# A change to a kernel

A Trainium2 kernel in raw Bass. Each change is traced through the code before it is run; then its result is given, and at the end why.

## The inputs

From the reference program:

~~~python
D_MODEL = 1024
BATCH = 1
SEQ = 1024
DEPTH = 1
DEC_BATCH = 8
DEC_SEQ = 8
PAST_LEN = 1024
PAGE_SIZE = 128
HEAD_DIM = 64
HEADS_PER_GROUP = 4
GROUPS = ((128, 1), (512, 4), (2048, 16))
N_GROUPS = 3
N_ATT_HEADS = N_GROUPS * HEADS_PER_GROUP
ATT_W = N_ATT_HEADS * HEAD_DIM
ATT_OUT_W = HEADS_PER_GROUP * HEAD_DIM
CONV_W = D_MODEL // 2
CONV_K = 3
D_FF = 4 * D_MODEL
N_BUCKETS = 32
MAX_DISTANCE = 2048
BLOCK = 128
EPS = 1e-6
SCALE = HEAD_DIM ** -0.5
SPLITS = (ATT_W, ATT_W, ATT_W, CONV_W, CONV_W, CONV_W, D_MODEL, D_MODEL)
PROJ_W = 3 * ATT_W + 3 * CONV_W + 2 * D_MODEL
kernel_name = "hybrid_dilated_attn_gated_conv_step"
_drawn_inputs = setup_inputs
def setup_inputs(seed: int = 0) -> dict:
    key = jax.random.key(seed)
    ks = jax.random.split(key, 20)
    f32 = jnp.float32
    n = lambda k, shape, s: jax.random.normal(k, shape, f32) * s
    wb = [min(win, PAST_LEN) for win, _ in GROUPS]
    return {
        "x_prompt": n(ks[0], (BATCH, SEQ, D_MODEL), 1.0),
        "x_sample": n(ks[1], (DEC_BATCH, DEC_SEQ, D_MODEL), 1.0),
        "cache_kv_g0": n(ks[2], (DEPTH, DEC_BATCH, wb[0], 2, HEADS_PER_GROUP, HEAD_DIM), 1.0),
        "cache_kv_g1": n(ks[3], (DEPTH, DEC_BATCH, wb[1], 2, HEADS_PER_GROUP, HEAD_DIM), 1.0),
        "cache_kv_g2": n(ks[4], (DEPTH, DEC_BATCH, wb[2], 2, HEADS_PER_GROUP, HEAD_DIM), 1.0),
        "state_conv": n(ks[5], (DEPTH, DEC_BATCH, CONV_K - 1, CONV_W), 1.0),
        "w_in": n(ks[6], (DEPTH, D_MODEL, PROJ_W), D_MODEL ** -0.5),
        "w_att_out": n(ks[7], (DEPTH, ATT_OUT_W, D_MODEL), ATT_OUT_W ** -0.5),
        "w_conv_out": n(ks[8], (DEPTH, CONV_W, D_MODEL), CONV_W ** -0.5),
        "w_o": n(ks[9], (DEPTH, D_MODEL, D_MODEL), D_MODEL ** -0.5),
        "conv_w": n(ks[10], (DEPTH, CONV_K, CONV_W), CONV_K ** -0.5),
        "conv_b": n(ks[11], (DEPTH, CONV_W), 0.02),
        "rel_bias": n(ks[12], (N_BUCKETS, N_ATT_HEADS), 0.5),
        "norm_mix": 1.0 + n(ks[13], (DEPTH, D_MODEL), 0.05),
        "norm_mlp": 1.0 + n(ks[14], (DEPTH, D_MODEL), 0.05),
        "w_ff1": n(ks[15], (DEPTH, D_MODEL, D_FF), D_MODEL ** -0.5),
        "w_ff2": n(ks[16], (DEPTH, D_FF, D_MODEL), D_FF ** -0.5),
        "norm_final": 1.0 + n(ks[17], (D_MODEL,), 0.05),
    }
def setup_inputs(seed=0):
    import zlib
    import numpy as np
    out = dict(_drawn_inputs(seed))
    spreads = {}
    factors = {'conv_b': 5.296}
    for name, (base, spread) in spreads.items():
        noise = np.random.default_rng([zlib.crc32(name.encode()), seed]).standard_normal(out[name].shape)
        drawn = base * np.exp(spread * noise) if base else spread * noise
        out[name] = __import__('jax').numpy.asarray(drawn.astype(out[name].dtype))
    for name, factor in factors.items():
        out[name] = (out[name] * factor).astype(out[name].dtype)
    return out
~~~

## The kernel

This version passes the check below. Parts that the changes do not touch are left out, as marked.

~~~python
from contextlib import ExitStack
import numpy as np
import concourse.bass as bass
from concourse import mybir
F32 = mybir.dt.float32
F32R = mybir.dt.float32r
ACT = mybir.ActivationFunctionType
ALU = mybir.AluOpType
AX_X = mybir.AxisListType.X
ds = bass.ds
P = 128
D = 1024
KD = D // P
# ... lines 14 to 16 left out
TOK = SEQ + SAMP
# ... lines 18 to 25 left out
N_BUCKETS, MAX_DISTANCE = 32, 2048
EPS = 1e-6
SCALE = HD ** -0.5
NEG = -1e30
HUGE = 3e38
CH = ((0, 352), (352, 368), (720, 368))
TABLE = 384
WARM = (28, 2)
# ... lines 34 to 40 stand in the diff
    large = exact + (np.log(np.maximum(n, 1) / exact) / np.log(MAX_DISTANCE / exact)
                     * (N_BUCKETS - exact)).astype(np.int32)
    return np.where(n < exact, n, np.minimum(large, N_BUCKETS - 1))
def bias_selector():
    sel = np.zeros((N_BUCKETS + 1, NG, TABLE), np.float32)
    for g, (win, dil) in enumerate(GROUPS):
        for w in range(TABLE):
            rel = DIAG0 - w
# ... lines 49 to 65 left out
class Step:
    def __init__(self, c, *terms):
        self.c, self.terms, self.p = c, terms, c % 2
        self.s, self.before = c, c // 2
        for factor, reg in terms:
            self.s = reg * factor + self.s
            self.before = reg * (factor // 2) + self.before
    def __add__(self, n):
        return Step(self.c + n, *self.terms)
def flat(ap):
    return ap.rearrange("p o t -> p (o t)")
def above_zero(value):
    return not isinstance(value, int) or value > 0
def wait_apart(eng, tab_in, *waits):
    values = [v if isinstance(v, int) else eng.compute_val(v) for _, v in waits]
    eng.wait_ge(tab_in, 16 * 6)
    for (sem, _), value in zip(waits, values):
        if above_zero(value):
            eng.wait_ge(sem, value)
def build(nc, x_p, x_s, ckv, state, w_in, w_att, w_conv, w_o, conv_w, conv_b, rel_bias, g_mix,
# ... lines 86 to 88 left out
    at = lambda name, shape, off, dt=F32: nc.alloc_sbuf_tensor_at(name, list(shape), dt, offset=base + off)
    RA, RB, RC, RW, RD = 0, 69632, 139264, 174080, 198656
    xhi = at("xhi", [P, KD, TOK], RA, F32R)
    xlo = at("xlo", [P, KD, TOK], RA + 34816, F32R)
    mhi = at("mhi", [P, KD, TOK], RA, F32R)
    mlo = at("mlo", [P, KD, TOK], RA + 34816, F32R)
    fhi = at("fhi", [P, KD, TOK], RA, F32R)
    flo = at("flo", [P, KD, TOK], RA + 34816, F32R)
# ... lines 97 to 108 left out
    ident = at("ident", [P, P], RD)
    cT = at("cT", [P, FC * 20], RD + 512)
    g2c = at("g2c", [P, KD], RD + 832)
    ssq = at("ssq", [P, 16], RD + 864)
    rst = at("rst", [P, 5, 16], RD + 928)
    st = [at(f"st{p}", [P, 16], RD + 1248 + 64 * p) for p in range(2)]
    stT = [at(f"stT{p}", [16, P], RD + 1376 + 512 * p) for p in range(2)]
    us = at("us", [P, NB_S, T_S + 2], RD + 2400)
    csb = at("csb", [P, FC, 18], RD + 2720)
    bias_s = at("bias_s", [32, 1176], RD + 3008)
    cst = at("cst", [18, CONV_W], RD + 7712)
    cO = at("cO", [P, 2, NG, P], RD + 7712)
    cC = at("cC", [P, 2, NG, P], RD + 10784)
    sm = at("sm", [32, 16], RD + 13856)
    ones = at("ones", [P, P], RD + 7712)
    ssqa = at("ssqa", [P, TOK], RD + 8224)
    sq2 = at("sq2", [P, TOK], RD + 3008)
    r2b = at("r2b", [P, TOK], RD + 3008)
    xt = at("xt", [P, TILES, D], RB)
    gb = at("gb", [P, D], RB + 36864)
    junk = at("junk", [P, D], RB + 40960)
    stg = [at(f"stg{p}", [P, TOK], RB + 45056 + 4352 * p) for p in range(2)]
    tm = [at(f"tm{p}", [P, TILES, P], RB + 53760 + 4608 * p) for p in range(2)]
    qT = [at(f"qT{p}", [HD, SEQ], RB + 4096 * p) for p in range(2)]
    kT = [at(f"kT{p}", [HD, SEQ], RB + 8192 + 4096 * p) for p in range(2)]
    vU = [at(f"vU{p}", [P, 8, HD], RB + 16384 + 2048 * p) for p in range(2)]
    bU = [at(f"bU{p}", [P, 2 * P], RB + 20480 + 1024 * p) for p in range(2)]
    pS = at("pS", [P, 8, 2 * P], RB + 22528)
    pT = at("pT", [P, 16 * P], RB + 30720)
    oS = [at(f"oS{p}", [HD, SEQ], RB + 38912 + 4096 * p) for p in range(2)]
    U = at("U", [P, FC, TOK], RB + 47104)
    z = at("z", [P, TOK], RB + 64512)
    kvc = at("kvc", [P, TILES, 2 * GW], RB)
    kTs = at("kTs", [P, 2, TILES * P], RB + 18432)
    cf = at("cf", [32, 18, P], RB + 52224)
    xs = at("xs", [32, 1176], RB + 27648)
    pTs = at("pTs", [P, 320], RB + 32384)
    qbd = at("qbd", [P, 6, 32], RB + 33664)
    kst = at("kst", [P, 6, T_S], RB + 34432)
    vn = at("vn", [NG * T_S, GW], RB + 34624)
    osn = at("osn", [32, GW], RB + 35648)
    sg = at("sg", [P, TOK], RB + 36864)
    ats = at("ats", [P, 2, SAMP], RB + 41216)
    cS = at("cS", [P, 2, P], RB + 41728)
    bb = at("bb", [P, TOK], RB + 47104)
    athi = at("athi", [P, 2, TOK], RB + 52224, F32R)
# ... lines 155 to 162 stand in the diff
    acc = at("acc", [P, 368], RD + 7712)
    yT = at("yT", [P, KD, TOK], RB)
    sqf = [at(f"sqf{p}", [P, TOK], RB + 34816 + 4352 * p) for p in range(2)]
    ssf = at("ssf", [P, TOK], RB + 43520)
    yt = [at(f"yt{p}", [P, D], RB + 47872 + 4096 * p) for p in range(3)]
    one = at("one", [P, 1], RD + 2720)
    gfc = at("gfc", [P, KD], RD + 2752)
    bank = [es.enter_context(nc.psum_tensor(f"bank{i}", [P, 512], F32)) for i in range(8)]
    scratch = lambda name, shape: nc.dram_tensor(name, shape, F32, kind="Internal").ap()
# ... lines 172 to 179 left out
    d_m = scratch("d_m", [KD, P, TOK])
    def sem(name):
        return es.enter_context(nc.semaphore(name))
    w_raw = [sem("weights_in0"), sem("weights_in1")]
    w_hi, w_lo, ready = sem("weights_hi"), sem("weights_lo"), sem("chunk_ready")
    taken = [sem(f"chunk{c}_taken") for c in range(3)]
    id_in, tab_in, gb_in, x_in = sem("identity_in"), sem("tables_in"), sem("g_mix_in"), [sem(f"x_in{t}") for t in range(TILES)]
    relb_one, ssq_one, toe_neg, sbias_neg = sem("mask_row_set"), sem("ssq_set"), sem("toeplitz_masked"), sem("sample_bias_masked")
    bt_pe, bt_a, bt_st, const_d = sem("table_multiplied"), sem("table_copied"), sem("table_stored"), sem("constants_copied")
    toe_in, toe_st, sb_in = sem("toeplitz_in"), sem("toeplitz_stored"), sem("sample_bias_in")
    x_sq, rs_d, rs_a = sem("x_squares"), sem("rstd_by_dve"), sem("rstd_root")
    x_scaled, x_pe, x_hi, x_lo = sem("x_scaled"), sem("x_turned"), sem("x_hi"), sem("x_lo")
    stg_a = sem("stage_prompt_tail")
    stg_st = [sem("stage_stored0"), sem("stage_stored1")]
    tm_pe, tm_a, tm_d = sem("token_major_turned"), sem("token_major_by_act"), sem("token_major_by_dve")
    tm_st = [sem("token_major_stored0"), sem("token_major_stored1")]
    u_in = [sem("unit_in0"), sem("unit_in1")]
    s_pe, s_d, s_a = sem("scores"), sem("scores_biased"), sem("scores_exp")
    pt_pe, pt_a, pt_d = sem("probs_turned"), sem("probs_by_act"), sem("probs_by_dve")
    pv_pe, o_a, o_d = sem("values"), sem("out_by_act"), sem("out_by_dve")
    o_st = [sem("out_stored0"), sem("out_stored1")]
    cs_d, cs_pe, cs_ev, cs_st = sem("state_gathered"), sem("state_turned"), sem("state_copied"), sem("state_stored")
    z_a, z_d, b_hi, b_lo = sem("z_first_term"), sem("z_terms"), sem("b_hi"), sem("b_lo")
    cf_in, cf_d, cf_a, cf_st = sem("stats_in"), sem("coef_by_dve"), sem("coef_exp"), sem("coef_stored")
    q_zero, k_in, q_in, v_in = sem("q_zeroed"), sem("sample_keys_in"), sem("sample_queries_in"), sem("sample_values_in")
    kt_pe, kt_a, kt_d = sem("keys_turned"), sem("keys_by_act"), sem("keys_by_dve")
    xq_pe, xq_d, xq_a, rl_d = sem("sample_scores"), sem("sample_biased"), sem("sample_exp"), sem("sample_sums")
# ... lines 207 to 215 stand in the diff
    gf_in, one_p, yT_d, sqf_a, ssf_p = sem("g_final_in"), sem("one_set"), sem("y_weighted"), sem("y_squares"), sem("y_squares_added")
    yn_pe, yn_d, yr_a = sem("y_norms"), sem("y_rstd"), sem("y_root")
    yt_pe, yt_a, yt_d = sem("y_turned"), sem("y_normed_by_act"), sem("y_normed_by_dve")
    y_st = [sem(f"y_stored{i}") for i in range(3)]
    block = es.enter_context(nc.Block())
    view = lambda w: w.rearrange("(k p) c -> p k c", p=P)
    W_IN, W_CONV, W_ATT, W_O, W_1 = (view(w) for w in (w_in, w_conv, w_att, w_o, w_ff1))
    W_2 = w_ff2.rearrange("(q k p) c -> q p k c", q=4, p=P)
# ... lines 224 to 231 left out
    def col(ap, h, n, lo, hi):
        return ap[:, h, lo:hi] if isinstance(h, int) else flat(ap[:, ds(h, 1), lo:hi])
    def stage_chunk(p, g, c):
        t0, n = CH[c]
        n = min(n, SEQ - t0)
        dil = GROUPS[g][1]
        if dil == 1:
            return stg[p][:, t0:t0 + n], bank[c][:, 0:n]
        return (stg[p][:, 0:SEQ].rearrange("p (r m) -> p m r", r=dil)[:, t0 // dil:(t0 + n) // dil, :],
# ... lines 241 to 257 left out
    def _(sp):
        def weights(src, nk, st_):
            if above_zero(st_.s - 1):
                sp.wait_ge(w_lo, st_.s - 1)
            sp.dma_start(wr[st_.p][:, 0:nk, :], src).then_inc(w_raw[st_.p], 16)
        for t in range(TILES):
# ... lines 264 to 267 left out
            if t in (2, 5):
                k = t // 5
                weights(W_IN[:, :, k * P:(k + 1) * P], KD, Step(k))
# ... lines 271 to 280 left out
        for k in range(2, 6):
            weights(W_IN[:, :, k * P:(k + 1) * P], KD, Step(k))
        with sp.Fori(0, 2) as i:
            for k in range(6):
                weights(W_IN[:, :, ds(i * ATT_W + (ATT_W + k * P), P)], KD, Step(6 + k, (6, i)))
        def unit_weights(g, i, p):
            weights(W_IN[:, :, ds(i * (2 * P) + (prompt_col[g] + p * P), P)], KD, Step(S_PROMPT + 4 * g + p, (2, i)))
# ... lines 288 to 319 left out
        def conv_weights(b):
            weights(W_CONV[:, :, ds(b * P, P)], FC, Step(S_SAMPLE, (2, b)))
        def gate_b_weights(b):
            weights(W_IN[:, :, ds(b * P + COL_GB, P)], KD, Step(S_SAMPLE + 1, (2, b)))
# ... lines 324 to 373 left out
        def sequence_loads(b):
# ... lines 375 to 382 left out
            if isinstance(b, int):
                sp.wait_ge(cf_d, 14)
                for g in range(NG):
                    sp.dma_start(d_c[g].rearrange("h t c -> (h t) c"), cf[:, 13 + g, :]).then_inc(cf_st, 16)
                sp.wait_ge(cf_st, 48)
            else:
                wait_apart(sp, tab_in, (cm_d, b * 3 - 3))
            combine_loads(b - 1)
        sequence_loads(1)
# ... lines 392 to 429 stand in the diff
        with nc.allow_non_contiguous_dma(reason="one column per 128 features"):
            sp.dma_start(gfc[:], g_fin.rearrange("(k p) -> p k", p=P)).then_inc(gf_in, 16)
        with sp.Fori(0, 4) as q:
            with sp.Fori(0, 4) as i:
                for p in range(2):
                    weights(W_1[:, :, ds(q * D + i * (2 * P) + p * P, P)], KD, Step(S_MLP + p, (16, q), (2, i)))
            with sp.Fori(0, 4) as i:
                for p in range(2):
                    weights(W_2[ds(q, 1)].rearrange("q p k c -> p (q k) c")[:, :, ds(i * (2 * P) + p * P, P)], KD,
                            Step(S_MLP + 8 + p, (16, q), (2, i)))
# ... lines 440 to 449 left out
    def _(pe):
        def chunk(st_, nk, c, hi, lo, tile_wait=None, k0=0, k1=None):
            if k0 == 0:
                if c == 0:
                    pe.wait_ge(w_lo, st_.s + 1)
                if above_zero(st_.s):
                    pe.wait_ge(taken[c], st_.s)
            t0, n = CH[c]
            for k in range(k0, k1 or nk):
                if tile_wait:
                    tile_wait(k)
                a, b = hi[:, k, t0:t0 + n], lo[:, k, t0:t0 + n]
                pe.matmul(bank[c][:, 0:n], wh[st_.p][:, k, :], a, start=(k == 0), stop=False)
                pe.matmul(bank[c][:, 0:n], wh[st_.p][:, k, :], b, start=False, stop=False)
                last = pe.matmul(bank[c][:, 0:n], wl[st_.p][:, k, :], a, start=False, stop=(k == nk - 1))
            if k1 in (None, nk):
                last.then_inc(ready, 1)
        def late(st_, hi, lo, split, ks):
            def tile(k):
                if k == 0:
                    pe.wait_ge(split, ks[0])
                if k in ks:
                    pe.wait_ge(split, k + 1)
            for c in range(3):
                chunk(st_, KD, c, hi, lo, tile if c == 0 else None, 0, ks[0])
            for c in range(3):
                chunk(st_, KD, c, hi, lo, tile if c == 0 else None, ks[0], KD)
# ... lines 477 to 497 left out
        def turn(kv, k, grp):
            if grp == 0:
                pe.wait_ge(stg_a, kv + 7)
                for c in range(3):
                    pe.wait_ge(taken[c], kv + 7)
# ... lines 503 to 608 left out
        def turn_keys(b, j):
# ... lines 610 to 612 left out
            for n, (hp, tile) in enumerate(KEYS[j]):
# ... lines 614 to 633 left out
        def turn_sample_probs(b):
            wait_apart(pe, tab_in, (kt_d, b * 4 + 2))
            pe.wait_ge(xq_a, b * 3 + 3)
            for n, c0 in enumerate([0] + [152 + P * m for m in range(8)]):
# ... lines 638 to 652 left out
        def sample(b):
            st0 = Step(S_SAMPLE, (2, b))
            if isinstance(b, int):
                for c in range(3):
                    chunk(st0, FC, c, bhi, blo)
                for j in range(5):
                    turn_keys(b, j)
            else:
                turn_keys(b, 0)
                turn_keys(b, 1)
                chunk(st0, FC, 0, bhi, blo)
# ... lines 664 to 666 left out
                chunk(st0, FC, 1, bhi, blo)
                turn_keys(b, 4)
                chunk(st0, FC, 2, bhi, blo)
            sample_scores(b)
            chunk(st0 + 1, KD, 0, xhi, xlo)
            chunk(st0 + 1, KD, 1, xhi, xlo)
            turn_sample_probs(b)
            chunk(st0 + 1, KD, 2, xhi, xlo)
            sample_values(b)
        pe.wait_ge(b_lo, 12)
        pe.wait_ge(pt_a, 36)
        pe.wait_ge(pt_d, 24)
        pe.wait_ge(o_a, 12)
        sample(0)
        with pe.Fori(1, NB_S) as b:
            sample(b)
# ... lines 683 to 689 stand in the diff
                pe.wait_ge(res_d, i * 6 + 3 * p)
                for t in range(TILES):
                    w = rows_of(t)
                    last = pe.transpose(bank[3 + t // 4][:, (t % 4) * P:(t % 4) * P + w], xp[p][0:w, t, :], ident[0:w, 0:w])
                    if t in (3, 7, 8):
# ... lines 695 to 706 stand in the diff
            for p in range(2):
                for c in range(3):
                    chunk(Step(S_OUT + p, (2, i)), KD, c, mhi, mlo)
        def quarter_up(q, first):
            with pe.Fori(first, 4) as i:
                for p in range(2):
                    for c in range(3):
                        chunk(Step(S_MLP + p, (16, q), (2, i)), KD, c, hhi, hlo)
        def quarter_down(q):
            with pe.Fori(0, 4) as i:
                for p in range(2):
                    for c in range(3):
# ... lines 719 to 723 left out
                        chunk(Step(S_MLP + 8 + p, (16, q), (2, i)), KD, c, fhi, flo,
                              quarter_split if p == 0 and c == 0 else None)
        late(Step(S_MLP), hhi, hlo, h_lo, (KD - 1,))
        for c in range(3):
            chunk(Step(S_MLP + 1), KD, c, hhi, hlo)
# ... lines 729 to 732 left out
        for c, (t0, n) in enumerate(CH):
            pe.matmul(bank[3 + c][:, 0:n], ones[:], ssqa[:, t0:t0 + n], start=True, stop=True).then_inc(n2_pe, 1)
# ... lines 735 to 744 left out
        for c in range(3):
            pe.wait_ge(taken[c], S_END)
        for t in range(TILES):
            w = rows_of(t)
            pe.wait_ge(yT_d, 3 * KD - 3 + sum((t * P + w) > t0 for t0, _ in CH))
# ... lines 750 to 763 left out
    def _(act):
        def split_hi(st_, nk):
            act.wait_ge(w_raw[st_.p], st_.before * 16 + 16)
            if above_zero(st_.s * 3 - 3):
                act.wait_ge(ready, st_.s * 3 - 3)
            act.activation(wh[st_.p][:, 0:nk, :], wr[st_.p][:, 0:nk, :], ACT.Copy).then_inc(w_hi, 1)
        def chunk_in(st_, c):
            act.wait_ge(ready, st_.s * 3 + (c + 1))
# ... lines 772 to 781 left out
        def split_x_hi(t):
            w = rows_of(t)
            for half in range(2):
                n = 2 * t + half
                act.wait_ge(x_pe, n + 1)
                act.activation(xhi[:, 4 * half:4 * half + 4, t * P:t * P + w],
                               bank[3 + n % 4][:].rearrange("p (k t) -> p k t", k=4)[:, :, 0:w], ACT.Copy).then_inc(x_hi, 1)
# ... lines 789 to 801 left out
        def token_major(kv, i, k):
            act.wait_ge(tm_pe, kv * 3 + 2)
            act.wait_ge(tm_st[k % 2], tm_before(k, i))
            act.activation(tm[k % 2][:, 4:8, :], bank[4][:].rearrange("p (i c) -> p i c", i=4), ACT.Copy).then_inc(tm_a, 1)
# ... lines 806 to 824 left out
        def qkv_step(st_, d_part, k, kv, i):
# ... lines 826 to 832 left out
            act.activation(*stage_chunk(p, g, 0), ACT.Copy).then_inc(taken[0], 1)
# ... lines 834 to 836 left out
            act.activation(*stage_chunk(p, g, 2), ACT.Copy).then_inc(stg_a, 1)
            act.activation(stg[p][:, SEQ:TOK], bank[2][:, SEQ - CH[2][0]:CH[2][1]], ACT.Copy).then_inc(taken[2], 1)
            act.wait_ge(stg_a, st_.s + 1)
            for c in range(3):
                act.wait_ge(taken[c], st_.s + 1)
# ... lines 842 to 864 left out
        def prompt_chunk(g, st_, f, c):
            t0, n = CH[c]
            if g == 0 and c != 1:
# ... lines 868 to 871 left out
                act.activation(col(U, f, FC, t0, t0 + n), bank[c][:, 0:n], ACT.Copy).then_inc(taken[c], 1)
            if g == 2:
                act.wait_ge(taken[c], st_.s + 1)
                act.activation(col(bhi, f, FC, t0, t0 + n), z[:, t0:t0 + n], ACT.Copy).then_inc(b_hi, 1)
        def probs_act(g, i, p, j):
# ... lines 877 to 879 left out
            act.activation(*probs_copy(g, j, bank[6 + (5 * p + j) % 2]), ACT.Copy).then_inc(pt_a, 1)
        for g in range(NG):
# ... lines 882 to 886 left out
            with act.Fori(0, 2) as i:
                for p in range(2):
# ... lines 889 to 910 left out
                    act.activation(*out_copy(g, p, 1), ACT.Copy).then_inc(o_a, 1)
                    act.wait_ge(pt_pe, i * 10 + (20 * g + 5 * p + 5))
                    act.activation(stT[p][:], bank[6 + (5 * p + 4) % 2][0:16, 0:P], ACT.Copy).then_inc(pt_a, 1)
# ... lines 914 to 918 left out
        def keys_act(b, j):
            act.wait_ge(kt_pe, b * 6 + (j + 1))
            if j < 4:
                c0 = P + 512 * (j % 2)
                act.activation(kTs[:, j // 2, c0:c0 + 512], bank[6][:], ACT.Copy).then_inc(kt_a, 1)
            else:
                act.activation(kTs[:, :, 0:P], bank[6][:, 0:256].rearrange("p (k c) -> p k c", k=2), ACT.Copy).then_inc(kt_a, 1)
# ... lines 926 to 929 left out
        def combined_hi(n):
            act.wait_ge(cf_st, 48)
            act.wait_ge(cm_d, n * 3 + 3)
            act.activation(athi[:, :, ds(n * P, P)], cS[:], ACT.Copy).then_inc(at_hi, 1)
        def sample_out(b):
            act.wait_ge(so_pe, b + 1)
            for h in range(NH):
                half, hp = 64 * (h % 2), h // 2
                act.activation(ats[half:half + 64, hp, ds(b * T_S, T_S)],
                               bank[4][half:half + 64, 32 * hp + 8 * h:32 * hp + 8 * h + 8], ACT.Copy).then_inc(ats_a, 1)
        def sample(b):
            st0 = Step(S_SAMPLE, (2, b))
            split_hi(st0 + 1, KD)
# ... lines 943 to 945 left out
            chunk_in(st0, 0)
            act.activation(bb[:, 0:352], bank[0][:, 0:352], ACT.Copy).then_inc(taken[0], 1)
# ... lines 948 to 951 left out
            chunk_in(st0, 2)
            act.activation(bb[:, 720:TOK], bank[2][:, 0:368], ACT.Copy).then_inc(taken[2], 1)
            split_hi(st0 + 2, KD)
            act.wait_ge(xq_d, b * 4 + 4)
            for k, (c0, w) in enumerate(((0, 152), (152, 512), (664, 512))):
# ... lines 957 to 963 left out
            for c, (t0, n) in enumerate(CH):
                chunk_in(st0 + 1, c)
                act.activation(sg[:, t0:t0 + n], bank[c][:, 0:n], ACT.Sigmoid).then_inc(taken[c], 1)
                if c == 0 and above_zero(b):
                    combined_hi(b - 1)
                if c == 2 and not above_zero(b):
                    coefficients_act()
            act.wait_ge(mb_d, b * 3 + 3)
            act.dma_start(d_m[ds(b, 1)].rearrange("o p t -> (o p) t"), bb[:]).then_inc(m_st, 16)
        sample(0)
# ... lines 974 to 981 stand in the diff
                act.wait_ge(ats_a, 32)
                act.activation(athi[:, :, SEQ:TOK], ats[:], ACT.Copy).then_inc(at_hi, 1)
            if p == 1:
                act.wait_ge(m_st, 16 * NB_S)
                act.wait_ge(at_lo, 9)
            for c, (t0, n) in enumerate(CH):
                chunk_in(st_, c)
# ... lines 989 to 1007 stand in the diff
                split_hi(st_ + 1, KD)
                for c in range(3):
                    act.wait_ge(taken[c], st_.s + 1)
                act.activation(col(hhi, j, KD, 0, TOK), col(x2, j, KD, 0, TOK), ACT.Copy, scale=g2c[:, ds(j, 1)]).then_inc(h_hi, 1)
                wait_apart(act, tab_in, (sqa_p, j))
                act.activation(sq2[:], col(x2, j, KD, 0, TOK), ACT.Square).then_inc(sq_a, 1)
        def up_act(q, i, p):
            st_ = Step(S_MLP + p, (16, q), (2, i))
            split_hi(st_ + 1, KD)
            for c, (t0, n) in enumerate(CH):
                e = q * 24 + (i * 6 + (3 * p + c))
                r = rel[(p + c) % 2]
                chunk_in(st_, c)
                act.wait_ge(f_lo, q * 24 + (i * 6 + max(3 * p + c - 1, 0)))
                act.activation(r[:, 0:n], bank[c][:, 0:n], ACT.Relu).then_inc(f_rel, 1)
                act.wait_ge(taken[c], st_.s + 1)
                act.activation(col(fhi, i * 2 + p, KD, t0, t0 + n), r[:, 0:n], ACT.Copy).then_inc(f_hi, 1)
        def down_act(q, i, p):
            split_hi(Step(S_MLP + 8 + p, (16, q), (2, i)) + 1, KD)
# ... lines 1027 to 1036 left out
        def squares(i, p):
            j = i * 2 + p
            if isinstance(i, int):
# ... lines 1040 to 1043 left out
            else:
                wait_apart(act, tab_in, (y_d, i * 6 + 3 * (3 * KD + p + 1)), (ssf_p, j - 1))
                act.activation(sqf[p][:], col(x2, j, KD, 0, TOK), ACT.Square).then_inc(sqf_a, 1)
# ... lines 1047 to 1059 left out
        for t in range(TILES):
# ... lines 1061 to 1064 left out
            act.activation(yt[t % 3][0:w, 0:512], bank[(2 * t) % 6][0:w, :], ACT.Copy,
                           scale=rst[0:w, 4, t:t + 1]).then_inc(yt_a, 1)
    @block.vector
    def _(dve):
        f32 = lambda ap: ap.bitcast(F32)
        def split_lo(st_, nk):
            dve.wait_ge(w_hi, st_.s + 1)
            dve.tensor_tensor(wl[st_.p][:, 0:nk, :], wr[st_.p][:, 0:nk, :], f32(wh[st_.p][:, 0:nk, :]),
                              ALU.subtract).then_inc(w_lo, 1)
        def chunk_in(st_, c):
            dve.wait_ge(ready, st_.s * 3 + (c + 1))
        def rstd(sem_d, base, sem_a, roots, sl):
# ... lines 1077 to 1080 left out
            dve.scalar_tensor_tensor(t, r, 1.0, r, ALU.mult, ALU.mult).then_inc(sem_d, 1)
            dve.wait_ge(sem_d, base + 2)
            dve.scalar_tensor_tensor(y, t, -0.5, v, ALU.mult, ALU.mult).then_inc(sem_d, 1)
            dve.wait_ge(sem_d, base + 3)
            dve.scalar_tensor_tensor(r, y, 1.5, r, ALU.add, ALU.mult).then_inc(sem_d, 1)
            dve.wait_ge(sem_d, base + 4)
        def rstd_x(n):
            dve.wait_ge(x_sq, 3 * n + 3)
            cut = slice(3 * n, 3 * n + 3)
            dve.tensor_scalar(rst[:, 0, cut], ssq[:, cut], 1.0 / D, EPS, ALU.mult, ALU.add).then_inc(rs_d, 1)
            rstd(rs_d, 5 * n + 1, rs_a, n + 1, (slice(None), cut))
        def scale_x(t):
            w = rows_of(t)
            dve.scalar_tensor_tensor(xt[0:w, t, :], xt[0:w, t, :], rst[0:w, 4, t:t + 1], gb[0:w, :],
                                     ALU.mult, ALU.mult).then_inc(x_scaled, 1)
        def split_x_lo(t):
            w = rows_of(t)
            for half in range(2):
# ... lines 1099 to 1101 left out
                dve.tensor_tensor(xlo[cut], bank[3 + n % 4][:].rearrange("p (k t) -> p k t", k=4)[:, :, 0:w],
                                  f32(xhi[cut]), ALU.subtract).then_inc(x_lo, 1)
# ... lines 1104 to 1123 left out
        def qkv_step(st_, k, kv, i):
# ... lines 1125 to 1133 left out
            dve.tensor_copy(*stage_chunk(p, g, 1)).then_inc(taken[1], 1)
# ... lines 1135 to 1147 left out
        def bias_scores(g, i, p, j):
# ... lines 1149 to 1152 left out
            for n in (2 * j, 2 * j + 1):
                lo = 0 if blocks(g)[n] else P
                c0 = (n % 2) * 256
                dve.tensor_tensor_reduce(pS[:, n, lo:2 * P], bank[3 + j % 2][:, c0 + lo:c0 + 256], bU[p][:, lo:2 * P],
                                         -SCALE, HUGE, ALU.add, ALU.min, st[p][:, n:n + 1]).then_inc(s_d, 1)
        def z_terms(f, i):
# ... lines 1159 to 1161 left out
            dve.tensor_copy(us[:, :, 2:2 + T_S], col(U, f, FC, SEQ, TOK).rearrange("p (b t) -> p b t", t=T_S)).then_inc(z_d, 1)
            zs = z[:, SEQ:TOK].rearrange("p (b t) -> p b t", t=T_S)
            dve.wait_ge(z_a, f + 1)
            for k in (1, 0):
                last(2 if k else 4)
                dve.scalar_tensor_tensor(z[:, 2 - k:SEQ], col(U, f, FC, 0, SEQ - 2 + k), w(k), z[:, 2 - k:SEQ],
                                         ALU.mult, ALU.add).then_inc(z_d, 1)
                dve.scalar_tensor_tensor(zs, us[:, :, k:k + T_S], w(k), zs, ALU.mult, ALU.add).then_inc(z_d, 1)
            last(6)
        def prompt_chunk(g, st_, f, c):
            t0, n = CH[c]
            if g == 0 and c == 1:
# ... lines 1174 to 1177 left out
                dve.tensor_copy(col(U, f, FC, t0, t0 + n), bank[c][:, 0:n]).then_inc(taken[c], 1)
            if g == 1:
                chunk_in(st_, c)
                u = col(U, f, FC, t0, t0 + n)
                dve.tensor_tensor(u, bank[c][:, 0:n], u, ALU.mult).then_inc(taken[c], 1)
            if g == 2:
                chunk_in(st_, c)
                dve.tensor_tensor(z[:, t0:t0 + n], bank[c][:, 0:n], z[:, t0:t0 + n], ALU.mult).then_inc(taken[c], 1)
                dve.wait_ge(b_hi, f * 3 + (c + 1))
                dve.tensor_tensor(col(blo, f, FC, t0, t0 + n), z[:, t0:t0 + n], f32(col(bhi, f, FC, t0, t0 + n)),
                                  ALU.subtract).then_inc(b_lo, 1)
# ... lines 1189 to 1192 left out
        for g in range(NG):
            if g:
                for c in range(3):
                    dve.wait_ge(taken[c], S_PROMPT + 4 * g)
# ... lines 1197 to 1231 left out
        def coefficient_exponents():
# ... lines 1233 to 1237 left out
            for g in range(NG):
                dve.tensor_tensor(like(T(7 + g), g), like(T(6), g), by_token(T(g), g), ALU.subtract).then_inc(cf_d, 1)
        def coefficients():
            for g in range(NG):
                dve.wait_ge(cf_a, g + 1)
                dve.tensor_tensor(like(T(10 + g), g), like(T(7 + g), g), by_token(T(3 + g), g), ALU.mult).then_inc(cf_d, 1)
            dve.wait_ge(cf_d, 8)
            dve.tensor_tensor(T(16), T(10), T(11), ALU.add).then_inc(cf_d, 1)
            dve.wait_ge(cf_d, 9)
            dve.tensor_tensor(T(17), T(16), T(12), ALU.add).then_inc(cf_d, 1)
# ... lines 1248 to 1250 left out
            for g in range(NG):
                dve.tensor_tensor(T(13 + g), T(7 + g), T(16), ALU.mult).then_inc(cf_d, 1)
# ... lines 1253 to 1255 left out
        def combined(n):
            dve.wait_ge(cm_in, n * 96 + 96)
            dve.tensor_tensor(cO[:], cO[:], cC[:], ALU.mult).then_inc(cm_d, 1)
            dve.wait_ge(cm_d, n * 3 + 1)
            if above_zero(n):
                dve.wait_ge(at_lo, n)
            dve.tensor_tensor(cS[:], cO[:, :, 0, :], cO[:, :, 1, :], ALU.add).then_inc(cm_d, 1)
            dve.wait_ge(cm_d, n * 3 + 2)
            dve.tensor_tensor(cS[:], cS[:], cO[:, :, 2, :], ALU.add).then_inc(cm_d, 1)
        def combined_lo(n):
            dve.wait_ge(at_hi, n + 1)
            dve.tensor_tensor(atlo[:, :, ds(n * P, P)], cS[:], f32(athi[:, :, ds(n * P, P)]), ALU.subtract).then_inc(at_lo, 1)
        def gated(b, st_, c):
            t0, n = CH[c]
            dve.wait_ge(taken[c], st_.s + 1)
            dve.tensor_tensor(bb[:, t0:t0 + n], bb[:, t0:t0 + n], sg[:, t0:t0 + n], ALU.mult).then_inc(mb_d, 1)
        def sample(b):
            st0 = Step(S_SAMPLE, (2, b))
            split_lo(st0 + 1, KD)
# ... lines 1275 to 1278 left out
            chunk_in(st0, 1)
            dve.tensor_copy(bb[:, 352:720], bank[1][:, 0:368]).then_inc(taken[1], 1)
            wait_apart(dve, tab_in, (xq_pe, b + 1), (kt_pe, b * 6))
            for k, (c0, w, src) in enumerate(((0, 152, 3), (152, 512, 4), (664, 512, 5))):
                dve.tensor_tensor_reduce(xs[:, c0:c0 + w], bank[src][0:32, 0:w], bias_s[:, c0:c0 + w],
                                         -SCALE, HUGE, ALU.add, ALU.min, sm[:, k:k + 1]).then_inc(xq_d, 1)
            dve.wait_ge(xq_d, b * 4 + 3)
            dve.tensor_reduce(sm[:, 3:4], sm[:, 0:3], AX_X, ALU.min).then_inc(xq_d, 1)
            split_lo(st0 + 2, KD)
# ... lines 1288 to 1291 left out
            dve.tensor_reduce(sm[:, 7:8], sm[:, 4:7], AX_X, ALU.add).then_inc(rl_d, 1)
# ... lines 1293 to 1307 left out
                dve.wait_ge(so_pe, b)
            dve.wait_ge(rl_d, b * 2 + 2)
            dve.tensor_scalar(osn[:], bank[3][0:32, 0:GW], sm[:, 8:9], None, ALU.mult).then_inc(sn_d, 1)
            if not above_zero(b):
                coefficients()
        dve.wait_ge(sb_in, 16 * 33)
        sample(0)
        with dve.Fori(1, NB_S) as b:
# ... lines 1316 to 1322 stand in the diff
                dve.wait_ge(at_hi, 9)
                dve.tensor_tensor(atlo[:, :, SEQ:TOK], ats[:], f32(athi[:, :, SEQ:TOK]), ALU.subtract).then_inc(at_lo, 1)
            for k in range(3):
# ... lines 1326 to 1351 stand in the diff
            for p in range(2):
                j, st_ = i * 2 + p, Step(S_OUT + p, (2, i))
                split_lo(st_ + 1, KD)
                for c, (t0, n) in enumerate(CH):
                    chunk_in(st_, c)
                    x = col(x2, j, KD, t0, t0 + n)
                    dve.tensor_tensor(x, bank[c][:, 0:n], x, ALU.add).then_inc(taken[c], 1)
                dve.wait_ge(h_hi, j + 1)
                dve.scalar_tensor_tensor(col(hlo, j, KD, 0, TOK), col(x2, j, KD, 0, TOK), g2c[:, ds(j, 1)],
                                         f32(col(hhi, j, KD, 0, TOK)), ALU.mult, ALU.subtract).then_inc(h_lo, 1)
        def up_dve(q, i, p):
            st_ = Step(S_MLP + p, (16, q), (2, i))
            split_lo(st_ + 1, KD)
            for c, (t0, n) in enumerate(CH):
# ... lines 1366 to 1368 left out
                dve.tensor_tensor(r[:, 0:n], bank[c][:, 0:n], r[:, 0:n], ALU.mult).then_inc(taken[c], 1)
                dve.wait_ge(f_hi, e)
                dve.tensor_tensor(col(flo, i * 2 + p, KD, t0, t0 + n), r[:, 0:n], f32(col(fhi, i * 2 + p, KD, t0, t0 + n)),
                                  ALU.subtract).then_inc(f_lo, 1)
        def down_dve(q, i, p, split=True):
            st_ = Step(S_MLP + 8 + p, (16, q), (2, i))
            if split:
                split_lo(st_ + 1, KD)
            for c, (t0, n) in enumerate(CH):
                e = q * 24 + (i * 6 + (3 * p + c))
                chunk_in(st_, c)
                dve.wait_ge(y_d, e)
                dve.tensor_tensor(acc[:, 0:n], bank[c][:, 0:n], r2b[:, t0:t0 + n], ALU.mult).then_inc(taken[c], 1)
                dve.wait_ge(taken[c], st_.s + 1)
                x = col(x2, i * 2 + p, KD, t0, t0 + n)
                dve.tensor_tensor(x, acc[:, 0:n], x, ALU.add).then_inc(y_d, 1)
                if isinstance(q, int) and q == 3:
                    dve.wait_ge(y_d, e + 1)
                    dve.tensor_scalar(col(yT, i * 2 + p, KD, t0, t0 + n), x, gfc[:, ds(i * 2 + p, 1)], None,
                                      ALU.mult).then_inc(yT_d, 1)
        def norm2():
            for c, (t0, n) in enumerate(CH):
                dve.wait_ge(n2_pe, c + 1)
                dve.tensor_scalar(r2b[:, t0:t0 + n], bank[3 + c][:, 0:n], 1.0 / D, EPS, ALU.mult, ALU.add).then_inc(r2_d, 1)
                dve.wait_ge(r2_d, 2 * c + 1)
                dve.reciprocal(r2b[:, t0:t0 + n], r2b[:, t0:t0 + n]).then_inc(r2_d, 1)
# ... lines 1395 to 1419 left out
        dve.tensor_scalar(rst[:, 0, 0:8], bank[6][:, 0:8], 1.0 / D, EPS, ALU.mult, ALU.add).then_inc(yn_d, 1)
        dve.tensor_scalar(rst[0:SAMP, 0, 8:9], bank[6][0:SAMP, 8:9], 1.0 / D, EPS, ALU.mult, ALU.add).then_inc(yn_d, 1)
        dve.wait_ge(yn_d, 2)
        rstd(yn_d, 2, yr_a, 1, (slice(None), slice(0, TILES)))
        for t in range(TILES):
# ... lines 1425 to 1428 left out
            dve.tensor_scalar(yt[t % 3][0:w, 512:D], bank[(2 * t + 1) % 6][0:w, :], rst[0:w, 4, t:t + 1], None,
                              ALU.mult).then_inc(yt_d, 1)
    @block.gpsimd
    def _(pool):
# ... lines 1433 to 1461 left out
                             bass.AP(d_bt.tensor, table(1, 0) + 127 - q, [[rowh, NH], [1, P]])).then_inc(sb_in, 16)
                pool.dma_start(part[:, 136 + r:144:4],
                             bass.AP(d_bt.tensor, table(1, 0) + DIAG0 - q, [[rowh, NH], [1, 2]])).then_inc(sb_in, 16)
                pool.dma_start(part[:, 664 + P * r + 64 * q:664 + P * r + 64 * q + 64],
                             bass.AP(d_bt.tensor, table(2, 0) + 191, [[rowh, NH], [1, 64]])).then_inc(sb_in, 16)
                pool.dma_start(part[:, 144 + t:145 + t],
                             bass.AP(d_bt.tensor, table(2, 0) + DIAG0, [[rowh, NH], [1, 1]])).then_inc(sb_in, 16)
        pool.wait_ge(pv_pe, 24)
# ... lines 1470 to 1481 stand in the diff
        pool.wait_ge(ones_p, 1)
        pool.memset(ssqa[:], 0.0).then_inc(ones_p, 1)
        pool.wait_ge(ones_p, 2)
        with pool.Fori(0, KD) as j:
            pool.wait_ge(sq_a, j + 1)
            pool.tensor_tensor(ssqa[:], ssqa[:], sq2[:], ALU.add).then_inc(sqa_p, 1)
            pool.wait_ge(sqa_p, j + 1)
        pool.memset(one[:], 1.0).then_inc(one_p, 1)
        pool.wait_ge(one_p, 1)
        for j in range(1, KD - 1):
            pool.wait_ge(sqf_a, j + 1)
            pool.tensor_tensor(ssf[:], sqf[0][:] if j == 1 else ssf[:], sqf[j % 2][:], ALU.add).then_inc(ssf_p, 1)
# ... lines 1494 to 1500 left out
def kernel(**inputs):
# ... lines 1502 to 1513 left out
    o = [nc.dram_tensor(f"out_{i}_dram", shape, F32, kind="ExternalOutput").ap() for i, shape in enumerate(_OUTS)]
# ... lines 1515 to 1520 left out
~~~

## The check

Each version is built for the chip and then run in the instruction-level simulator with its race detector on. The run must end, and the outputs must be finite and agree with the reference within bounds. A version can fail by a data race, a semaphore race, a deadlock, NaN or inf, wrong values, a read of memory that it has not written, or a refusal by the build. The simulator fills memory that was never written with NaN and refuses most reads of bytes that still belong to an earlier tile.

## Change 1, to the kernel above

~~~diff
--- before.py
+++ after.py
@@ -34,7 +34,7 @@
 DIAG0 = 255
 COL_Q, COL_B, COL_C, COL_H, COL_GA, COL_GB = 0, 2304, 2816, 3328, 3840, 4864
 PROJ_W = 5888
-S_QKV, S_PROMPT, S_SAMPLE, S_GATE, S_MIX, S_OUT, S_MLP, S_END = 0, 18, 30, 46, 54, 62, 70, 134
+S_QKV, S_PROMPT, S_SAMPLE, S_GATE, S_OUT, S_MLP, S_END = 0, 18, 30, 46, 62, 70, 134
 def bucket(dist):
     n = np.asarray(dist)
     exact = N_BUCKETS // 2
@@ -155,8 +155,7 @@
     atlo = at("atlo", [P, 2, TOK], RB + 60928, F32R)
     xp = [at(f"xp{p}", [P, TILES, P], RB + 8192 + 4608 * p) for p in range(2)]
     sga = at("sga", [P, KD, TOK], RB + 17408)
-    ml = [at(f"ml{j}", [P, TOK], RB + 4352 * j if j < 2 else RA + 34816 + 4352 * j) for j in range(KD)]
-    mt = [at(f"mt{p}", [P, TOK], off) for p, off in enumerate((RB + 8704, RB + 13056, RD + 3008))]
+    ml = [at(f"ml{p}", [P, TOK], off) for p, off in enumerate((RB, RD + 3008))]
     hhi = at("hhi", [P, KD, TOK], RB, F32R)
     hlo = at("hlo", [P, KD, TOK], RB + 34816, F32R)
     rel = [at(f"rel{i}", [P, 368], RD + off) for i, off in enumerate((1248, 12576))]
@@ -207,9 +206,9 @@
     sv_pe, sn_d, so_pe, ats_a = sem("sample_values"), sem("sample_normed"), sem("sample_out_turned"), sem("sample_out")
     mb_d, m_st = sem("gated_convolution"), sem("gates_stored")
     cm_in, cm_d, at_hi, at_lo = sem("combine_in"), sem("combined"), sem("att_hi"), sem("att_lo")
-    res_in, mix_in = [sem("residual_in0"), sem("residual_in1")], [sem(f"mix_in{j}") for j in range(KD)]
+    res_in, mix_in = [sem("residual_in0"), sem("residual_in1")], [sem("mix_in0"), sem("mix_in1")]
     res_pe, res_d = sem("residual_turned"), sem("residual_copied")
-    mt_p, m_hi, m_lo = sem("mixed"), sem("m_hi"), sem("m_lo")
+    m_d, m_hi, m_lo = sem("mixed"), sem("m_hi"), sem("m_lo")
     sq_a, sqa_p, h_hi, h_lo = sem("x2_squares"), sem("squares_added"), sem("h_hi"), sem("h_lo")
     ones_p, n2_pe, r2_d = sem("ones_set"), sem("norm2_sum"), sem("norm2")
     f_rel, f_hi, f_lo, y_d = sem("relu"), sem("f_hi"), sem("f_lo"), sem("mlp_added")
@@ -392,38 +391,37 @@
         with sp.Fori(2, NB_S) as b:
             sequence_loads(b)
         def gate_a_weights(i, p):
-            weights(W_IN[:, :, ds(i * (2 * P) + (COL_GA + p * P), P)], KD, Step(S_GATE + p, (2, i)))
+            weights(W_IN[:, :, ds(i * (2 * P) + (COL_GA + p * P), P)], KD, Step(S_GATE + 2 * p, (4, i)))
         def residual_loads(i, p):
             if above_zero(i * 6 + 3 * (p - 1)):
                 sp.wait_ge(res_pe, i * 6 + 3 * (p - 1))
             j = i * 2 + p
             sp.dma_start(xp[p][:, 0:8, :], x_p[0].rearrange("(t p) d -> p t d", p=P)[:, :, ds(j * P, P)]).then_inc(res_in[p], 16)
             sp.dma_start(xp[p][0:SAMP, 8, :], xs_dram[:, ds(j * P, P)]).then_inc(res_in[p], 16)
-        def mix_weights(j):
-            weights(W_ATT[:, :, j * P:(j + 1) * P], 2, Step(S_MIX + j))
-        def mix_loads(j):
-            sp.dma_start(ml[j][:], d_m[j]).then_inc(mix_in[j], 16)
+        def mix_weights(i, p):
+            weights(W_ATT[:, :, ds(i * (2 * P) + p * P, P)], 2, Step(S_GATE + 2 * p + 1, (4, i)))
+        def mix_loads(i, p):
+            if i * 2 + p >= 2:
+                sp.wait_ge(m_d, i * 2 + p - 1)
+            sp.dma_start(ml[p][:], d_m[i * 2 + p]).then_inc(mix_in[p], 16)
         gate_a_weights(0, 0)
         sp.wait_ge(cm_d, 21)
         combine_loads(NB_S - 1)
-        gate_a_weights(0, 1)
+        mix_weights(0, 0)
         sp.wait_ge(sv_pe, NB_S)
         for p in range(2):
             residual_loads(0, p)
         sp.wait_ge(m_st, 16 * NB_S)
-        mix_loads(0)
-        with sp.Fori(1, 4) as i:
+        mix_loads(0, 0)
+        gate_a_weights(0, 1)
+        mix_weights(0, 1)
+        mix_loads(0, 1)
+        for i in range(1, 4):
             for p in range(2):
                 gate_a_weights(i, p)
                 residual_loads(i, p)
-        mix_weights(0)
-        sp.wait_ge(res_pe, 21)
-        mix_loads(1)
-        mix_weights(1)
-        sp.wait_ge(ready, 3 * S_MIX)
-        for j in range(2, KD):
-            mix_loads(j)
-            mix_weights(j)
+                mix_weights(i, p)
+                mix_loads(i, p)
         with sp.Fori(0, 4) as i:
             for p in range(2):
                 weights(W_O[:, :, ds(i * (2 * P) + p * P, P)], KD, Step(S_OUT + p, (2, i)))
@@ -683,7 +681,7 @@
         turn_sample_out(NB_S - 1)
         with pe.Fori(0, 4) as i:
             for p in range(2):
-                st_ = Step(S_GATE + p, (2, i))
+                st_ = Step(S_GATE + 2 * p, (4, i))
                 chunk(st_, KD, 0, xhi, xlo)
                 pe.wait_ge(ats_a, 32)
                 pe.wait_ge(res_in[p], i * 32 + 32)
@@ -695,12 +693,13 @@
                         last.then_inc(res_pe, 1)
                 chunk(st_, KD, 1, xhi, xlo)
                 chunk(st_, KD, 2, xhi, xlo)
-        pe.wait_ge(at_lo, 9)
-        with pe.Fori(0, 4) as i:
-            for p in range(2):
+                pe.wait_ge(at_lo, 9)
                 for c in range(3):
-                    chunk(Step(S_MIX + p, (2, i)), 2, c, athi, atlo)
-        late(Step(S_OUT), mhi, mlo, m_lo, (KD - 3, KD - 2, KD - 1))
+                    chunk(st_ + 1, 2, c, athi, atlo)
+        for k in range(KD):
+            pe.wait_ge(m_lo, k + 1)
+            for c in range(3):
+                chunk(Step(S_OUT), KD, c, mhi, mlo, None, k, k + 1)
         for c in range(3):
             chunk(Step(S_OUT + 1), KD, c, mhi, mlo)
         with pe.Fori(1, 4) as i:
@@ -974,8 +973,8 @@
         with act.Fori(1, NB_S) as b:
             sample(b)
         def gate_act(i, p):
-            j, st_ = i * 2 + p, Step(S_GATE + p, (2, i))
-            split_hi(st_ + 1, KD)
+            j, st_ = i * 2 + p, Step(S_GATE + 2 * p, (4, i))
+            split_hi(st_ + 1, 2)
             if isinstance(i, int) and p == 0:
                 sample_out(NB_S - 1)
                 combined_hi(NB_S - 1)
@@ -989,19 +988,15 @@
                 act.activation(col(sga, j, KD, t0, t0 + n), bank[c][:, 0:n], ACT.Sigmoid).then_inc(taken[c], 1)
         for p in range(2):
             gate_act(0, p)
+            split_hi(Step(S_GATE + 2 * p + 2), KD)
         with act.Fori(1, 4) as i:
             for p in range(2):
                 gate_act(i, p)
-        def m_split_hi(j):
-            act.wait_ge(mt_p, j + 1)
-            act.activation(mhi[:, j, :], mt[j % 3][:], ACT.Copy).then_inc(m_hi, 1)
-        split_hi(Step(S_MIX + 1), 2)
-        for j in range(6):
-            split_hi(Step(S_MIX + 2 + j), 2)
-            m_split_hi(j)
-        split_hi(Step(S_OUT), KD)
-        for j in (6, 7):
-            m_split_hi(j)
+                split_hi(Step(S_GATE + 2 * p + 2, (4, i)), KD)
+        act.wait_ge(ready, 3 * (S_OUT - 1))
+        for j in range(KD):
+            act.wait_ge(m_d, j + 1)
+            act.activation(mhi[:, j, :], sga[:, j, :], ACT.Copy).then_inc(m_hi, 1)
         with act.Fori(0, 4) as i:
             for p in range(2):
                 j, st_ = i * 2 + p, Step(S_OUT + p, (2, i))
@@ -1316,7 +1311,8 @@
             sample(b)
         def gate_dve(i, p):
             j = i * 2 + p
-            split_lo(Step(S_GATE + 1 + p, (2, i)), KD)
+            st_ = Step(S_GATE + 2 * p, (4, i))
+            split_lo(st_ + 1, 2)
             if isinstance(i, int) and p == 0:
                 combined(NB_S - 1)
                 combined_lo(NB_S - 1)
@@ -1326,26 +1322,43 @@
                 dve.wait_ge(res_pe, j * 3 + (k + 1))
                 n = 512 if k < 2 else SAMP
                 dve.tensor_copy(col(x2, j, KD, 512 * k, 512 * k + n), bank[3 + k][:, 0:n]).then_inc(res_d, 1)
+            split_lo(st_ + 2, KD)
+        def mixed(i, p):
+            st_, j = Step(S_GATE + 2 * p + 1, (4, i)), i * 2 + p
+            for c, (t0, n) in enumerate(CH):
+                chunk_in(st_, c)
+                dve.wait_ge(taken[c], st_.s)
+                g = col(sga, j, KD, t0, t0 + n)
+                dve.tensor_tensor(g, bank[c][:, 0:n], g, ALU.mult).then_inc(taken[c], 1)
+        def add_convolution(i, p):
+            st_, j = Step(S_GATE + 2 * p + 1, (4, i)), i * 2 + p
+            for c in range(3):
+                dve.wait_ge(taken[c], st_.s + 1)
+            dve.wait_ge(mix_in[p], i * 16 + 16)
+            g = col(sga, j, KD, 0, TOK)
+            dve.tensor_tensor(g, g, ml[p][:], ALU.add).then_inc(m_d, 1)
+        def m_split_lo(j):
+            dve.wait_ge(m_hi, j + 1)
+            dve.tensor_tensor(mlo[:, j, :], sga[:, j, :], f32(mhi[:, j, :]), ALU.subtract).then_inc(m_lo, 1)
         for p in range(2):
             gate_dve(0, p)
-        with dve.Fori(1, 4) as i:
+            mixed(0, p)
+            add_convolution(0, p)
+        with dve.Fori(1, 3) as i:
             for p in range(2):
                 gate_dve(i, p)
-        def mixed(st_, nk_next, j):
-            split_lo(st_ + 1, nk_next)
-            if j >= 3:
-                dve.wait_ge(m_lo, j - 2)
-            for c, (t0, n) in enumerate(CH):
-                chunk_in(st_, c)
-                dve.tensor_tensor(mt[j % 3][:, t0:t0 + n], bank[c][:, 0:n], sga[:, j, t0:t0 + n], ALU.mult).then_inc(taken[c], 1)
-        def m_split_lo(j):
-            dve.wait_ge(m_hi, j + 1)
-            dve.tensor_tensor(mlo[:, j, :], mt[j % 3][:], f32(mhi[:, j, :]), ALU.subtract).then_inc(m_lo, 1)
-        for j in range(KD):
-            mixed(Step(S_MIX + j), 2 if j < KD - 1 else KD, j)
-            if j >= 2:
-                m_split_lo(j - 2)
-        for j in (6, 7):
+                mixed(i, p)
+                add_convolution(i, p)
+        gate_dve(3, 0)
+        mixed(3, 0)
+        add_convolution(3, 0)
+        gate_dve(3, 1)
+        m_split_lo(0)
+        mixed(3, 1)
+        for j in range(1, 5):
+            m_split_lo(j)
+        add_convolution(3, 1)
+        for j in range(5, KD):
             m_split_lo(j)
         dve.wait_ge(res_d, 24)
         with dve.Fori(0, 4) as i:
@@ -1470,12 +1483,6 @@
         pool.wait_ge(sbias_neg, 1)
         pool.memset(qbd[:], 0.0).then_inc(q_zero, 1)
         pool.wait_ge(q_zero, 1)
-        for j in range(KD):
-            for c in range(3):
-                pool.wait_ge(taken[c], S_MIX + 1 + j)
-            pool.wait_ge(mix_in[j], 16)
-            pool.tensor_tensor(mt[j % 3][:], mt[j % 3][:], ml[j][:], ALU.add).then_inc(mt_p, 1)
-            pool.wait_ge(mt_p, j + 1)
         pool.wait_ge(at_lo, 9)
         pool.wait_ge(q_zero, 1)
         pool.memset(ones[:], 1.0).then_inc(ones_p, 1)
~~~

### Trace

1. The diff, hunk by hunk.
 - Constants: `S_MIX` goes. Steps 46 to 61 become gate (even) and mix (odd) in pairs.
 - Buffers: `mt` goes; `ml` has two slots, RB and RD+3008, each 4352 bytes.
 - Semaphores: two `mix_in`; `mt_p` becomes `m_d`.
 - SP: gate weights, residual loads, mix weights and mix loads interleave; banks untouched.
 - PE: the mix chunk follows each gate chunk in banks 0 to 2; the first output step is walked by k with `m_lo`.
 - ACT: `split_hi` order; `mhi` copied from `sga`.
 - DVE: `mixed` and `add_convolution` in place in `sga`; `Fori(1, 3)` with the last trip written out as `gate_dve(3, 0)` and `gate_dve(3, 1)`.
 - Pool: the block adding `ml` to `mt` goes.

2. Step numbering. Gate is `Step(S_GATE + 2 * p, (4, i))`: (0,0) gives 46, (0,1) gives 48, (2,1) gives 56, (3,1) gives 60. Mix is one more, ending at 61, and `S_OUT` is 62. Parity puts gates in slot 0 and mixes in slot 1. For 60, `before` is 24 + 2*3 = 30 = 60//2. SP issues 46, 47, 48, 49, then four per `i`, in step order. Closed.

3. Can the weight splits deadlock? `split_hi(s)` waits `ready` >= 3s-3, which is step s-2 finished. DVE splits s+2 inside `gate_dve` before `mixed(s+1)`. That needs step s finished on PE, which needs `taken[c]` >= s from the previous `mixed`, already executed. SP reaches weight s+2 after `mix_loads(j)`, whose wait is `m_d` >= j-1; DVE has done j additions by then. At j=7 it needs 6 and has 7. Closed.

4. Slot reuse of `ml`. Load j overwrites slot p last read by addition j-2, complete at `m_d` = j-1, the value awaited. `mix_in[p]` reaches i*16+16, the value awaited by `add_convolution`. No second load on one semaphore is in flight.

5. Who used RD+3008 before `ml[1]`? `bias_s` spans 3008 to 7712 and DVE reads it for the scores. The load follows `sp.wait_ge(sv_pe, NB_S)`, behind `xq_a`, behind `xq_d`. Afterwards `sq2` is written by ACT after `m_d` reached 8. `ml[0]` at RB covers `kvc`, read on PE before `sv_pe`. Closed.

6. `mhi` over `xhi`. The last reader of `xhi` and `xlo` is step 60; `act.wait_ge(ready, 3 * (S_OUT - 1))` is 183 = 3*61, its end. `mlo` follows `m_hi`. PE reads tile k after `m_lo` >= k+1. The k-sliced chunk increments `ready` only when `k1` equals 8. Closed.

7. Mix arithmetic. `mixed` waits `ready` and `taken[c]` >= s, so ACT's sigmoid of that chunk is complete, then writes `sga[j]` in place from one PSUM and one SBUF operand, legal on VectorE. `add_convolution` waits all three `taken` at s+1 before reading. Closed.

8. The removed Pool block took its `taken` and `mix_in` waits with it. Pool now goes from `q_zero` to `pool.wait_ge(at_lo, 9)` and then `pool.memset(ones[:], 1.0)` at RD+7712 to 8224, then `ssqa` at 8224 to 12576. These cover `cO` (7712 to 10784) and part of `cC` (10784 to 13856). Is every use of `cO` and `cC` over when `at_lo` is 9? The first `combined(7)` is: `cm_d` = 24 is awaited by `combined_hi`, giving `at_hi` 8, awaited by `combined_lo`. The question stands only if `combined` runs again.

9. Does it run again? The guard in `gate_dve` is `if isinstance(i, int) and p == 0:`, followed by `combined(NB_S - 1)`, `combined_lo(NB_S - 1)`, `dve.wait_ge(at_hi, 9)` and the `atlo[:, :, SEQ:TOK]` subtraction. Before the change only `gate_dve(0, 0)` passed an integer with p = 0; `i` was a loop register for the rest. Now the peeled trip calls `gate_dve(3, 0)` with the Python integer 3, so the guard is true and the whole block is emitted a second time. ACT keeps `Fori(1, 4)`, so its guard is taken once only.

10. The second emission, in numbers. `cm_in` >= 768 is already met. `cO = cO * cC` runs at RD+7712. Pool has been free since `at_lo` 9 to write `ones` and `ssqa` over these same bytes. DVE awaits no `ones_p` here and Pool awaits nothing from this trip before those memsets, so nothing orders the two. Data race on SBUF.

11. More of it. `dve.wait_ge(cm_d, 22)` and `23` are met by the old count of 24, so each add reads the previous DVE result with no effective wait. The Trainium skill's VectorE page warns that program order and DRAIN do not make a same-engine read-after-write safe. This is a second race, independent of Pool's timing.

12. `cS` at RB+41728 lies in `sga[5]` (39168 to 43520), which holds the finished gated sum of tile 5, not yet copied to `mhi`. It is overwritten with the product. The `ats` at RB+41216 also lies there, so the `atlo` tail is recomputed from `sga[5]` bytes.

13. Are the `atlo` writes ordered with PE? PE's mix step 59 reads `atlo` after `at_lo` >= 9, long met. Step 59 also needs `w_lo` 60, given by `split_lo(st_ + 1, 2)`, which stands before the repeated block. Its `taken` wait is on ACT's sigmoids. So PE may read `atlo` while DVE rewrites it: another race, in the last trip.

14. Remaining places. `gate_dve(3, 1)` has p = 1, so the guard is false. The tail order is sound: `m_split_lo(0)` needs only step 60 and `m_d` 1, and the addition of tile 7 precedes its split. No deadlock arises from the repeated block, since its waits are all already met.

15. Weighing. The repeated block follows directly from the integer 3 meeting an unchanged guard. It brings unordered accesses to `cO` against Pool's `ones` and `ssqa`, unguarded chains on `cO` and `cS`, and `atlo` against PE. Wrong values through `sga[5]` would follow too, but the race detector should object before the outputs are compared. Extra increments of `cm_d` and `at_lo` after satisfied waits make a semaphore report possible but less likely. The forecast is a data race.

Verdict before the run: it fails with a data race (chance of passing: 3 in 100).

### Result

The version read memory that it had not written, or went out of bounds.

~~~text
RuntimeError: Attempt to read data for sbuf tensor cO_83 (id: 40) accessed memory that's potentially conflicting with
  - ones_86 (line 89, 
~~~

## Trying a fix

Steps 9 and 10 found it: `cO_83` is read by the `combined(NB_S - 1)` that `gate_dve(3, 0)` emits again, and `ones_86` is Pool's memset over RD+7712. The message, cut after `line 89`, reports a conflicting read. The guard must admit trip 0 alone.

~~~diff
--- before.py
+++ after.py
@@ -1314,5 +1314,5 @@
             st_ = Step(S_GATE + 2 * p, (4, i))
             split_lo(st_ + 1, 2)
-            if isinstance(i, int) and p == 0:
+            if isinstance(i, int) and i == 0 and p == 0:
                 combined(NB_S - 1)
                 combined_lo(NB_S - 1)
~~~

The combine block is emitted once, so `cm_d` ends at 24 and `at_lo` at 9, and every read of `cO` precedes Pool's memsets. The same guard closes the writes to `cS` in `sga[5]` and to `atlo`. No wait counted the extra increments, so no deadlock should arise. The remaining risk is a fault in the rest of the change, such as slot reuse, that the first error hid. Chance of passing: 88 in 100.

The patched version passed the check.

The run confirms that the check accepts the version once the block is emitted for trip 0 alone; the patched version was not run on a chip. The patch cures the fault, adds no wait and gives up no overlap and no part of the change. `gate_act` keeps the same form of guard, `if isinstance(i, int) and p == 0:`, which is harmless while its later trips stay in `Fori(1, 4)`. The flag could instead be an argument of `gate_dve`.

## Why change 1 failed

The check's stated rule decides: most reads of bytes that by then belong to another tensor are refused, and this VectorE read of `cO` was one of them. Before the change `i` was a loop register after trip 0, so the guard let the block through once.

A chip would be harmed, by the code (not run). The second `combined` writes `cS` inside the unsplit `sga[5]`, and `combined_lo` rewrites part of `atlo` from the bad product.

The trace in hindsight. Steps 8 to 10 reached the cause; step 15 chose the wrong class with "the race detector should object before the outputs are compared". It weighed the race against wrong values and a semaphore report, and never against the check's refusal of a read of bytes that hold another tile's data. Step 10 called the pair unordered, and no printed wait does order them, but it did not place them in time. The last wait that can hold Pool before the memset is `at_lo` 9, reached in tile 0 (the `q_zero` wait after it is already met), while DVE must first finish tiles 0 to 5 and reach tile 6. The memset is therefore very likely done when the second read comes.

The further harm in steps 11 to 13 comes from the same repeated block, which is absent from the patched version.

To carry over. When a loop trip is peeled into a call with a Python integer, recheck every `isinstance(i, int)` guard in the called function, and for a block that is emitted twice check which tensor owns its operand bytes at the second time.
